# A change to a kernel

A Trainium2 kernel in raw Bass for eight cores. Each change is traced through the code before it is run; then its result is given, and at the end why.

## The inputs

From the reference program:

~~~python
D_MODEL = 1024
BATCH = 8
SEQ = 2048
DEPTH = 4
DEC_BATCH = 128
DEC_SEQ = 8
PAST_LEN = 16384
PAGE_SIZE = 128
POOL_WINDOWS = (2, 4, 8, 16)
N_POOL_GROUPS = len(POOL_WINDOWS)
POOL_GROUP_DIM = D_MODEL // 8
WIDTH_A = N_POOL_GROUPS * POOL_GROUP_DIM
POOL_BUF = max(POOL_WINDOWS) - 1
CHUNK = 128
N_SGU_HEADS = 8
SGU_HEAD_DIM = D_MODEL // N_SGU_HEADS
WIDTH_B = N_SGU_HEADS * SGU_HEAD_DIM
D_FF = 4 * D_MODEL
D_IN = WIDTH_A + 2 * WIDTH_B + 2 * D_MODEL
EPS = 1e-6
kernel_name = "pool_sgu_gated_hybrid_step"
def setup_inputs(seed: int = 0) -> dict:
    key = jax.random.key(seed)
    ks = jax.random.split(key, 24)
    f32 = jnp.float32
    def nrm(k, shape, scale):
        return jax.random.normal(k, shape, f32) * scale
    return {
        "x_prompt": nrm(ks[0], (BATCH, SEQ, D_MODEL), 1.0),
        "x_sample": nrm(ks[1], (DEC_BATCH, DEC_SEQ, D_MODEL), 1.0),
        "state_pool": nrm(ks[2], (DEPTH, DEC_BATCH, POOL_BUF, WIDTH_A), 1.0),
        "w_in": nrm(ks[3], (DEPTH, D_MODEL, D_IN), D_MODEL ** -0.5),
        "w_pool_grp": nrm(ks[4], (DEPTH, N_POOL_GROUPS, POOL_GROUP_DIM, POOL_GROUP_DIM), POOL_GROUP_DIM ** -0.5),
        "pool_scale": 1.0 + nrm(ks[5], (DEPTH, WIDTH_A), 0.1),
        "w_spatial": nrm(ks[6], (DEPTH, N_SGU_HEADS, CHUNK, CHUNK), 0.1),
        "b_spatial": 1.0 + nrm(ks[7], (DEPTH, N_SGU_HEADS, CHUNK), 0.1),
        "ln_v_g": 1.0 + nrm(ks[8], (DEPTH, WIDTH_B), 0.05),
        "ln_v_b": nrm(ks[9], (DEPTH, WIDTH_B), 0.02),
        "w_branch_a": nrm(ks[10], (DEPTH, WIDTH_A, D_MODEL), WIDTH_A ** -0.5),
        "w_branch_b": nrm(ks[11], (DEPTH, WIDTH_B, D_MODEL), WIDTH_B ** -0.5),
        "w_out": nrm(ks[12], (DEPTH, D_MODEL, D_MODEL), D_MODEL ** -0.5),
        "w_up": nrm(ks[13], (DEPTH, D_MODEL, D_FF), D_MODEL ** -0.5),
        "w_down": nrm(ks[14], (DEPTH, D_FF, D_MODEL), D_FF ** -0.5),
        "g_pre_mix": 1.0 + nrm(ks[15], (DEPTH, D_MODEL), 0.05),
        "g_post_mix": 1.0 + nrm(ks[16], (DEPTH, D_MODEL), 0.05),
        "g_pre_ffn": 1.0 + nrm(ks[17], (DEPTH, D_MODEL), 0.05),
        "g_post_ffn": 1.0 + nrm(ks[18], (DEPTH, D_MODEL), 0.05),
    }
~~~

## The kernel

This version passes the check below. Parts that the changes do not touch are left out, as marked.

~~~python
import numpy as np
from contextlib import ExitStack
import concourse.bass as bass
import concourse.mybir as mybir
from concourse.bass_utils import run_bass_kernel_spmd
F32 = mybir.dt.float32
BF16 = mybir.dt.bfloat16
I32 = mybir.dt.int32
AF = mybir.ActivationFunctionType
ALU = mybir.AluOpType
D = 1024
DIN = 4608
DFF = 4096
DEPTH = 4
NCORES = 8
SEQ = 2048
EPS = 1e-6
NTOK = SEQ + 128
TM = 768
B_TOK = [0, 768, 1536]
B_NT = [6, 6, 5]
B_NPR = [768, 768, 512]
C_A, C_U, C_V, C_GA, C_GB = 0, 512, 1536, 2560, 3584
NSLOT = 4
NSG = 5
NX = 3
NH = 5
ROT = 7
B_T, B_AUX = 6, 7
LAG = 12
AW = 896
LD = 16
NPHASE = 6 * DEPTH
LAST = NPHASE - 1
def is_ffn(p):
    return p % 6 >= 3
def blk(p):
    return p % 3
def mixno(p):
    return (p // 6) * 3 + p % 3
def nt(p):
    return B_NT[blk(p)]
def tiles_before(p):
    return (p // 3) * 17 + 6 * (p % 3)
def half_before(m):
    return (m // 3) * 17 + 6 * (m % 3)
def subs(p):
    return [(0, 384), (384, 128 * nt(p) - 384)]
def h_serial(p, i):
    return 17 + tiles_before(p) + i
def h_needed(p, i):
    return tiles_before(p) + i
def v_of(p, idx):
    return divmod(idx, nt(p))
def order(p):
    n = nt(p)
    out = []
    if is_ffn(p):
        out += [("up", i) for i in range(64)]
        for half in range(2):
            by_tile = p == LAST and half == 1
            for ks in range(2 if by_tile else 4):
                out += [("dn", half * n + i, ks) for i in range(n)]
            if by_tile:
                out += [("dn", n + i, ks) for i in range(n) for ks in (2, 3)]
        return out
    first = [("a", i) for i in range(8)]
    second = [("v", i) for i in range(2 * n)]
    out += second + first if p == 0 else first + second
    for k in range(16):
        out.append(("u", k))
        if k >= LAG:
            out.append(("sp", k - LAG))
        if k >= 8 and blk(p) == 0:
            out.append(("mg", k - 8))
    for k in range(18):
        if k < 16:
            out.append(("ga", k))
        if k >= 2:
            out.append(("ba", k - 2))
        if 16 - LAG + k < 16:
            out.append(("sp", 16 - LAG + k))
    for k in range(18):
        if k < 16:
            out.append(("gb", k))
        if k >= 2:
            out.append(("bb", k - 2))
    out += [("out", i) for i in range(2 * n)]
    return out
ORDER = [order(p) for p in range(NPHASE)]
PACE = {"a": 1.3, "v": 1.7, "u": 1.3, "sp": 0.0, "mg": 0.0, "ga": 0.4, "ba": 0.0, "gb": 1.3, "bb": 1.3, "out": 0.0,
        "up": 1.3, "dn": 0.6}
def steps_of(p):
    if p == 0:
        return 27
    n = nt(p - 1)
    if not is_ffn(p - 1):
        return n + 2 + 5 + 2 * (n - 1) + 4
    if p - 1 >= NPHASE - 3:
        return n + 2 + 3 + 2 * (n - 1) + 1
    return n + 2 + 6 + 2 * (n - 1) + 4 + n
def pace(g):
    if g[0] == "u" and g[1] >= LAG - 2:
        return 0.3
    return PACE[g[0]]
def spread(p, count, end=1.0):
    w = [pace(g) for g in ORDER[p]]
    total, acc, at, out = sum(w) * end, 0.0, 0, []
    for x in w:
        acc += x
        upto = min(count, int(count * acc / total + 1e-6))
        out.append(range(at, upto))
        at = upto
    if at < count:
        out[-1] = range(out[-1].start, count)
    return out
STEPS = [spread(p, steps_of(p), 0.9 if is_ffn(p) else 1.0) for p in range(NPHASE)]
def prep_layer(p):
    if p == 0:
        return 0
    return p // 6 + 1 if p % 6 == 5 and p < LAST else None
def prep_at(p):
    n = len(ORDER[p])
    out = [None] * n
    if prep_layer(p) is not None:
        first, pitch = (10, 2) if p == 0 else (16, 7)
        for k in range(10):
            out[first + pitch * k] = k
    return out
PREP = [prep_at(p) for p in range(NPHASE)]
BANK = {}
BEFORE = {}
def plan_banks():
    users = [None] * ROT
    users[B_T] = (0, "T", 16)
    b = 0
    for p in range(NPHASE):
        for g in ORDER[p]:
            if g[0] == "dn" and g[2] > 0:
                continue
            key = (p, g[0], g[1])
            if p == 0 and b == B_T:
                b = 0
            BANK[key] = b
            BEFORE[key] = users[b]
            users[b] = key
            b = (b + 1) % ROT
plan_banks()
def slab_order(p):
    if is_ffn(p):
        return [("up", s) for s in range(8)] + [("dn", s) for s in range(8)]
    a = ["a", "v0", "v1"] if p else ["v0", "v1", "a"]
    return [(x, 0) for x in a + ["u0", "u1", "ga0", "ba", "ga1", "gb0", "bb0", "gb1", "bb1", "out0", "out1"]]
SLABS = []
SLAB = {}
for _p in range(NPHASE):
    for _name in slab_order(_p):
        SLAB[(_p, *_name)] = len(SLABS)
        SLABS.append((_p, *_name))
def build():
    nc = bass.Bass("TRN2", target_bir_lowering=False)
    def din(name, shape):
        return nc.dram_tensor(name, shape, F32, kind="ExternalInput").ap()
    def dout(name, shape):
        return nc.dram_tensor(name, shape, F32, kind="ExternalOutput").ap()
    xp = din("xp", [SEQ, D])
    xs = din("xs", [128, D])
    sp_in = din("sp", [DEPTH, 240, 512])
    w_in = din("w_in", [DEPTH, D, DIN])
    w_pg = din("w_pg", [DEPTH, 4, 128, 128])
    pool_scale = din("pool_scale", [DEPTH, 512])
    w_sp = din("w_sp", [DEPTH, 8, 128, 128])
    b_sp = din("b_sp", [DEPTH, 1024])
    ln_g = din("ln_g", [DEPTH, 1024])
    ln_b = din("ln_b", [DEPTH, 1024])
    w_ba = din("w_ba", [DEPTH, 512, D])
# ... lines 177 to 180 left out
    g_pre_mix, g_post_mix, g_pre_ffn, g_post_ffn = [
        din(n, [DEPTH, D]) for n in ("g_pre_mix", "g_post_mix", "g_pre_ffn", "g_post_ffn")]
    c_ident = din("c_ident", [128, 128])
    c_tril = din("c_tril", [128, 128])
    c_bmask = din("c_bmask", [128, 128])
# ... lines 186 to 192 left out
    w_mg = nc.dram_tensor("w_mg", [DEPTH, 128, 4096], BF16, kind="Internal").ap()
    with ExitStack() as es:
        def sb(name, shape, dt):
            return es.enter_context(nc.sbuf_tensor(name, shape, dt))
        def sem(name):
            return es.enter_context(nc.semaphore(name))
        hT = sb("hT", [128, 8, NTOK], BF16)
        R = sb("R", [128, 32 * TM], BF16)
# ... lines 201 to 225 left out
        ident = sb("ident", [128, 128], F32)
        ident16 = sb("ident16", [128, 128], BF16)
        trilT = sb("trilT", [128, 128], F32)
        bmask = sb("bmask", [128, 128], F32)
# ... lines 230 to 247 left out
        ps = [es.enter_context(nc.psum_tensor(f"ps{i}", [128, 512], F32)) for i in range(8)]
# ... lines 249 to 271 left out
        post_in, pre_in = sem("post_in"), sem("pre_in")
        const_in, id_in, id16_in, rep_in, pst_in = (
            sem("const_in"), sem("id_in"), sem("id16_in"), sem("rep_in"), sem("pst_in"))
        wsp_in, bsb_in, bb_in, wpg_in = sem("wsp_in"), sem("bsb_in"), sem("bb_in"), sem("wpg_in")
        stg_in, lng_in, lnb_in = sem("stg_in"), sem("lng_in"), sem("lnb_in")
# ... lines 277 to 305 left out
        def act_a_count(p, idx):
            m = mixno(p)
            before = 24 * (m // 3) + 8 * (m % 3) + 8 * (m // 3)
            return before + idx + 1 + (2 * max(0, idx - 3) if blk(p) == 2 else 0)
        def slab_freed(k):
            p, name, s = SLABS[k]
            m, n = mixno(p), nt(p)
            if name == "up":
                return pe_done["up"], 64 * m + 8 * s + 8
            v = 2 * half_before(m)
            if name == "dn":
                half, ks = divmod(s, 4)
                return (pe_dnk, 6 * m + 3 * half + ks + 1) if ks < 3 else (pe_done["dn"], v + n * (half + 1))
            return {
                "a": (pe_done["a"], 8 * m + 8),
                "v0": (pe_done["v"], v + n),
                "v1": (pe_done["v"], v + 2 * n),
                "u0": (pe_done["u"], 16 * m + 8),
                "u1": (pe_done["u"], 16 * m + 16),
                "ga0": (pe_done["ga"], 16 * m + 8),
                "ga1": (pe_done["ga"], 16 * m + 16),
                "ba": (pe_done["ba"], 16 * m + 16),
                "gb0": (pe_done["gb"], 16 * m + 8),
                "gb1": (pe_done["gb"], 16 * m + 16),
                "bb0": (pe_done["bb"], 16 * m + 8),
                "bb1": (pe_done["bb"], 16 * m + 16),
                "out0": (pe_done["out"], v + n),
                "out1": (pe_done["out"], v + 2 * n),
            }[name]
        def slab_view(k):
            p, name, _ = SLABS[k]
            t = wslot[k % NSLOT]
            if name == "ba":
                return t[:, :].rearrange("p (k n) -> p k n", k=4)
            return t[:, :].rearrange("p (k n) -> p k n", k=8)
        def slab_source(k):
            p, name, s = SLABS[k]
            l = p // 6
            if name == "up":
                w, c0 = w_up[l], 512 * s
            elif name == "dn":
                w, c0 = w_down[l, 1024 * (s % 4):1024 * (s % 4 + 1), :], 512 * (s // 4)
            elif name == "ba" and blk(p):
                return w_mg[l].rearrange("p (k n) -> p k n", k=4)
            elif name == "ba":
                return w_ba[l].rearrange("(k p) n -> p k n", p=128)
            elif name[:2] == "bb":
                w, c0 = w_bb[l], 512 * int(name[-1])
            elif name[:3] == "out":
                w, c0 = w_out[l], 512 * int(name[-1])
            elif name == "a":
                w, c0 = w_in[l], C_A
            else:
                w, c0 = w_in[l], {"v": C_V, "u": C_U, "ga": C_GA, "gb": C_GB}[name[:-1]] + 512 * int(name[-1])
            return w.rearrange("(k p) n -> p k n", p=128)[:, :, c0:c0 + 512]
        def x_src(tile):
            return xs if tile == 16 else xp[128 * tile:128 * (tile + 1), :]
        def x_dst(tile):
            return ys if tile == 16 else yp[128 * tile:128 * (tile + 1), :]
        def tile_no(p, i):
            return 6 * blk(p) + i
        def lngcol(l, c):
            return pcB[:, l * 8 + c:l * 8 + c + 1]
        def pscol(l, g):
            return pcB[:, 32 + l * 4 + g:32 + l * 4 + g + 1]
        def sample_seqs(g, npr):
            return aext[:, g, LD + npr:LD + npr + 368].rearrange("p (q r) -> p q r", r=23)
        def hT_wait(e, serial):
            if serial < 6:
                e.wait_ge(dve_hT, serial + 1)
            elif serial < 17:
                e.wait_ge(act_hT, serial - 6 + 1)
            else:
                e.wait_ge(hT_in[serial % 17], 16 * (serial // 17))
        def htok_free(e, serial):
            old = serial - NH
            if old >= 17:
                e.wait_ge(hT_in[old % 17], 16 * (old // 17))
            elif old >= 0:
                e.wait_ge(pe_T, old + 1)
        def kind0(p):
            return not is_ffn(p)
        def part(q, s, part_name):
            n = nt(q)
            base = n + 2
            if part_name == "sq":
                return s if s < n else None
            if part_name == "rs":
                return 0 if s == n + 1 else None
            if part_name == "rs2":
                return 0 if not kind0(q) and s == base + 6 + 2 * (n - 1) + 2 else None
            if part_name == "h" and not kind0(q):
                first, pitch = base + 6 + 2 * (n - 1) + 3, 1
            else:
                first, pitch = base + {"p1": 0, "p2": 3, "st": 6, "h": 5}[part_name], 2
            i, off = divmod(s - first, pitch)
            return i if off == 0 and 0 <= i < n else None
        def makes_h(q):
            return q < NPHASE - 3
        def init_part(s, part_name):
            first1, first2 = {"sq": (0, 14), "rs": (7, 20), "h": (8, 21), "t": (9, 22)}[part_name]
            if part_name == "rs":
                return {first1: 0, first2: 1}.get(s)
            if first1 <= s < first1 + 6:
                return 6 + s - first1
            if first2 <= s < first2 + 5:
                return 12 + s - first2
            return None
        def tensor_program(pe):
            n_aux = [0]
            n_auxw = [0]
            def transpose_h(serial):
                q = serial % NH
                pv = ps[B_T][:, :].bitcast(BF16).rearrange("p (c t) -> p c t", c=8)
                if serial > 0:
                    hT_wait(pe, serial - 1)
                pe.wait_ge(dve_h, serial + 1)
                if serial == 0:
                    pe.wait_ge(id16_in, 16)
                last = None
                for c in range(8):
                    last = pe.transpose(out=pv[:, c, :], in_=htok[q][:, c * 128:(c + 1) * 128], identity=ident16[:])
                last.then_inc(pe_T, 1)
            def aux_free():
                if n_aux[0]:
                    pe.wait_ge(dve_aux, n_aux[0])
                n_aux[0] += 1
            def prep(l, k):
                if k == 9:
                    aux_free()
                    pe.wait_ge(wpg_in, 16 * (l + 1))
                    pv = ps[B_AUX][:, 0:256].bitcast(BF16)
                    for gg in range(4):
                        last = pe.transpose(out=pv[:, gg * 128:(gg + 1) * 128], in_=wpg[:, gg, :], identity=ident16[:])
                    last.then_inc(pe_aux, 1)
                    return
                if k == 0:
                    if l == 0:
                        aux_free()
                        pe.wait_ge(pst_in, 32)
                        pe.wait_ge(id_in, 16)
                        pe.transpose(out=ps[B_AUX][:, 0:48], in_=stage[2][0:48, 0:128],
                                     identity=ident[0:48, 0:48]).then_inc(pe_aux, 1)
                    return
                h0 = 4 * ((k - 1) % 2)
                aux_free()
                last = None
                if k <= 2:
                    pe.wait_ge(wsp_in, 16 * (l + 1))
                    for hh in range(4):
                        last = pe.transpose(out=ps[B_AUX][:, hh * 128:(hh + 1) * 128],
                                            in_=stage[0][:, (h0 + hh) * 128:(h0 + hh + 1) * 128], identity=ident[:])
                elif k <= 4:
                    if l == 0:
# ... lines 460 to 472 left out
            def sample_state(l, hh):
                aux_free()
                pe.wait_ge(stg_in, 32 * (l + 1))
                stg = stage[2][:, :].rearrange("p (a f) -> p a f", a=2)
                last = None
                for g in range(4):
                    last = pe.transpose(out=ps[B_AUX][:, g * 128:g * 128 + 120], in_=stg[0:120, hh, g * 128:(g + 1) * 128],
                                        identity=ident[0:120, 0:120])
                last.then_inc(pe_aux, 1)
            def a_outputs(p, which):
# ... lines 483 to 494 left out
                last.then_inc(pe_aux, 1)
            for p in range(NPHASE):
                l, m, n, t0 = p // 6, mixno(p), nt(p), B_TOK[blk(p)]
                sub = subs(p)
# ... lines 499 to 501 left out
                def need_h(i):
                    while hT_seen[0] < i:
                        hT_seen[0] += 1
                        hT_wait(pe, h_needed(p, hT_seen[0]))
                slab_seen = set()
                def slab(name, s=0):
                    k = SLAB[(p, name, s)]
                    if k not in slab_seen:
                        pe.wait_ge(slab_in[k % NSLOT], 16 * (k // NSLOT + 1))
                        slab_seen.add(k)
                    return slab_view(k)
                for pos, g in enumerate(ORDER[p]):
                    kind, idx = g[0], g[1]
                    if kind != "dn" or g[2] == 0:
                        key = (p, kind, idx)
                        bank = ps[BANK[key]]
                        if BEFORE[key] is not None:
                            free_sem, free_val = bank_read(BEFORE[key])
                            pe.wait_ge(free_sem, free_val)
# ... lines 521 to 529 left out
                    elif kind == "v":
                        half, i = v_of(p, idx)
                        if p == 0 and idx == 0:
                            for first in range(4):
                                transpose_h(first)
                        if p == 0 and half == 0 and 0 < i < 3:
                            transpose_h(i + 3)
# ... lines 537 to 620 left out
                    else:
# ... lines 622 to 632 left out
                        elif i == n - 1:
                            last.then_inc(pe_dnk, 1)
                    if samp and not is_ffn(p):
                        if g == ("a", 1) or g == ("a", 3):
                            sample_state(l, idx // 2)
                        if g == ("v", 1) or g == ("v", 5):
                            a_outputs(p, idx // 4)
                    for s in STEPS[p][pos]:
                        if p == 0:
                            serial = init_part(s, "t")
                            if serial is not None:
                                transpose_h(serial)
                    if PREP[p][pos] is not None:
                        prep(prep_layer(p), PREP[p][pos])
        def prep_aux_count(l):
            return 10 + 13 * l
        def scalar_program(act):
            def square0(i, serial_wait=None):
                c = act_c["sq0"]
                if c:
                    act.wait_ge(act_sq0, c)
                act.activation(out=sqj[:, :], in_=oT[:, i, :], func=AF.Square,
                               accum_out=ssq[:, i:i + 1]).then_inc(act_sq0, 1)
                act_c["sq0"] += 1
            act_c = {"sq0": 0}
            def copy_h(serial):
                pv = ps[B_T][:, :].bitcast(BF16).rearrange("p (c t) -> p c t", c=8)
                tile = serial % 17
                act.wait_ge(pe_T, serial + 1)
                act.activation(out=hT[:, :, tile * 128:(tile + 1) * 128], in_=pv, func=AF.Copy).then_inc(act_hT, 1)
            def boundary(q, s):
                tb = tiles_before(q)
                i = part(q, s, "sq")
                if i is not None:
                    if tb + i:
                        act.wait_ge(act_sq, tb + i)
                    if tb and i == 0:
                        act.wait_ge(act_st, min(tb, tiles_before(NPHASE - 3)))
                    if i == 0:
                        act.wait_ge(*bank_read((q, "dn" if is_ffn(q) else "out", 2 * nt(q) - 1)))
                    if q == 0 and i == 0:
                        act.wait_ge(act_sq0, 17)
                    act.activation(out=sqj[:, :], in_=oT[:, i, :], func=AF.Square,
                                   accum_out=ssq[:, i:i + 1]).then_inc(act_sq, 1)
                if not makes_h(q):
                    return
                i = part(q, s, "st")
                if i is not None:
                    act.wait_ge(dve_p2, tb + i + 1)
                    if i:
# ... lines 683 to 685 left out
                    tile = tile_no(q, i)
                    dst = ms[:, tile:tile + 1] if kind0(q) else ssq[:, i:i + 1]
                    act.activation(out=sqj[:, :], in_=oT[:, i, :], func=AF.Square, accum_out=dst).then_inc(act_st, 1)
            def out_free(p, i):
                if p == 0:
                    act.wait_ge(dve_h, 12 + i + 1 if i < 5 else 12)
                    return
                q = p - 1
                if i < nt(q):
                    act.wait_ge(x_out[i], 16 * stores(q, i))
                    if makes_h(q):
                        act.wait_ge(dve_h, h_serial(q, i) + 1)
                        act.wait_ge(act_st, tiles_before(q) + i + 1)
                else:
                    act.wait_ge(x_out[i], 16 * stores(q - 1, i))
            for p in range(NPHASE):
# ... lines 702 to 716 left out
                for pos, g in enumerate(ORDER[p]):
# ... lines 718 to 720 left out
                    if kind == "a":
# ... lines 722 to 736 left out
                        if samp and n0 + N > npr:
# ... lines 738 to 744 left out
                            act.activation(out=stage[1][:, j * 128:(j + 1) * 128], in_=bank[:, o0:o0 + 128],
                                           func=AF.Copy).then_inc(act_a, 1)
                        if idx == 7 and not samp:
                            act.wait_ge(act_a, act_a_count(p, 7))
                            act.wait_ge(act_head, m + 1)
# ... lines 750 to 781 left out
                    elif kind in ("ga", "gb"):
                        N = sub[idx % 2][1]
# ... lines 784 to 805 left out
                    elif kind == "dn" and g[2] == 3:
# ... lines 807 to 812 left out
                        if p == LAST:
# ... lines 814 to 820 left out
                            if half == 1:
# ... lines 822 to 824 left out
                                act.activation(out=rr[:, i:i + 1], in_=rrl[:, i:i + 1], func=AF.Exp,
                                               scale=-0.5).then_inc(act_fr, 1)
                    for s in STEPS[p][pos]:
                        if p == 0:
                            serial = init_part(s, "sq")
                            if serial is not None:
                                i = serial % 6
                                act.wait_ge(x0_in[i], 32 if serial < 12 else 48)
                                square0(i)
                            serial = init_part(s, "t")
                            if serial is not None:
                                copy_h(serial)
                        else:
                            boundary(p - 1, s)
        def stores(q, i):
            return sum(1 for p in range(q + 1) if i < nt(p))
        def vector_program(v):
            own = [0]
            def mark(inst):
                inst.then_inc(dve_own, 1)
                own[0] += 1
                return own[0]
            n_aux = [0]
            def aux_ready():
                n_aux[0] += 1
                v.wait_ge(pe_aux, n_aux[0])
# ... lines 851 to 868 left out
            def newton_free():
                v.wait_ge(dve_own, own[0])
                if rs_n[0]:
                    v.wait_ge(dve_rs, rs_n[0])
            def rsqrt_plain(n):
                newton_free()
                mark(v.tensor_scalar(out=nra[:, 0:n], in0=ssq[:, 0:n], scalar1=1.0 / 1024.0, scalar2=EPS,
                                     op0=ALU.mult, op1=ALU.add))
                newton(n, rr[:, 0:n], dve_rs)
                rs_n[0] += 1
            def eps_term(q):
                n, t0 = nt(q), 6 * blk(q)
                v.wait_ge(act_st, tiles_before(q - 3) + n)
                v.wait_ge(dve_own, own[0])
                k = mark(v.tensor_scalar(out=epsq[:, 0:n], in0=ms[:, t0:t0 + n], scalar1=1.0 / 1024.0, scalar2=EPS,
                                         op0=ALU.mult, op1=ALU.add))
                v.wait_ge(dve_own, k)
                mark(v.scalar_tensor_tensor(out=epsq[:, 0:n], in0=epsq[:, 0:n], scalar=EPS, in1=epsq[:, 0:n],
                                            op0=ALU.mult, op1=ALU.mult))
            def rsqrt_eps(n):
                newton_free()
                mark(v.scalar_tensor_tensor(out=nra[:, 0:n], in0=ssq[:, 0:n], scalar=1.0 / 1024.0, in1=epsq[:, 0:n],
                                            op0=ALU.mult, op1=ALU.add))
                newton(n, rr[:, 0:n], dve_rs)
                rs_n[0] += 1
            def h_of_input(serial, i):
                htok_free(v, serial)
                v.scalar_tensor_tensor(out=htok[serial % NH][:, :], in0=oT[:, i, :], scalar=rr[:, i:i + 1], in1=g_pre[:],
                                       op0=ALU.mult, op1=ALU.mult).then_inc(dve_h, 1)
            def boundary(q, s):
                tb, n = tiles_before(q), nt(q)
                if part(q, s, "rs") is not None:
                    if kind0(q):
                        v.wait_ge(act_sq, tb + n)
                        rsqrt_plain(n)
                    else:
                        eps_term(q)
                        v.wait_ge(act_sq, tb + n)
                        rsqrt_eps(n)
                i = part(q, s, "p1")
                if i is not None:
                    if i == 0:
                        v.wait_ge(dve_rs, rs_n[0])
                        v.wait_ge(post_in, 16 * (q // 3 + 1))
                    v.scalar_tensor_tensor(out=oT[:, i, :], in0=oT[:, i, :], scalar=rr[:, i:i + 1], in1=g_post[:],
                                           op0=ALU.mult, op1=ALU.mult).then_inc(dve_p1, 1)
                i = part(q, s, "p2")
                if i is not None:
                    v.wait_ge(dve_p1, tb + i + 1)
                    v.wait_ge(x_in[(tb + i) % NX], 16 * ((tb + i) // NX + 1))
                    v.tensor_tensor(out=oT[:, i, :], in0=oT[:, i, :], in1=xin[(tb + i) % NX][:], op=ALU.add).then_inc(dve_p2, 1)
                if not makes_h(q):
                    return
                if part(q, s, "rs2") is not None:
                    v.wait_ge(act_st, tb + n)
                    rsqrt_plain(n)
                i = part(q, s, "h")
                if i is not None:
                    serial = h_serial(q, i)
                    htok_free(v, serial)
                    if i == 0:
                        v.wait_ge(pre_in, 16 * (q // 3 + 2))
                        if not kind0(q):
                            v.wait_ge(dve_rs, rs_n[0])
                    if kind0(q):
                        v.wait_ge(dve_p2, tb + i + 1)
                        v.tensor_tensor(out=htok[serial % NH][:, :], in0=oT[:, i, :], in1=g_pre[:], op=ALU.mult).then_inc(dve_h, 1)
# ... lines 936 to 973 left out
            def sample_state(hh):
                aux_ready()
                for g in range(4):
                    dst = sample_seqs(g, 512)[:, hh * 8:(hh + 1) * 8, 0:15]
                    inst = v.tensor_copy(out=dst, in_=ps[B_AUX][:, g * 128:g * 128 + 120].rearrange("p (q r) -> p q r", r=15))
                inst.then_inc(dve_aux, 1)
            def a_outputs(which):
                aux_ready()
                if which == 0:
                    v.tensor_copy(out=stage[2][0:15, 0:512], in_=ps[B_AUX][0:15, :]).then_inc(dve_aux, 1)
                else:
                    v.tensor_copy(out=stage[1][:, 512:1024], in_=ps[B_AUX][:, :]).then_inc(dve_aux, 1)
# ... lines 986 to 989 left out
                def E(off, length):
                    if kind == "p":
                        return aext[:, g, LD + c0 + off:LD + c0 + off + length]
                    return sample_seqs(g, npr)[:, :, 15 + off:15 + off + length]
                def Tm(t, off, length):
                    if kind == "p":
                        return t[:, 15 + off:15 + off + length]
                    return t[:, 0:368].rearrange("p (q r) -> p q r", r=23)[:, :, 15 + off:15 + off + length]
# ... lines 998 to 1023 left out
            def pooling(p):
# ... lines 1025 to 1029 left out
                for seg in segs:
# ... lines 1031 to 1037 left out
                    for gA, gB in ((3, 2), (1, 0)):
                        if own[0]:
                            v.wait_ge(dve_own, own[0])
                        A = pool_chain(p, gA, seg, tmpA[0], tmpA[1], t3A)
                        B = pool_chain(p, gB, seg, tmpB[0], tmpB[1], t3B)
                        a = b = True
                        while a or b:
                            if a:
                                a = next(A, "end") != "end"
                                if a:
                                    yield
                            if b:
                                b = next(B, "end") != "end"
                                if b:
                                    yield
            def v_finish(p):
                l, m, n = p // 6, mixno(p), nt(p)
                samp = blk(p) == 2
                v.wait_ge(dve_vst, 2 * half_before(m) + 2 * n)
                for i in range(n):
                    mark(v.bn_aggr(out=vmv[:, i, :], in_=vstats[:, i, :, :].rearrange("p a s -> p (a s)")))
                newton_free()
                mark(v.tensor_scalar(out=nra[:, 0:n], in0=vmv[:, 0:n, 1], scalar1=EPS, scalar2=None, op0=ALU.add))
                newton(n, vrs[:, 0:n], dve_rs)
                rs_n[0] += 1
                v.wait_ge(dve_rs, rs_n[0])
                v.scalar_tensor_tensor(out=vnm[:, 0:n], in0=vmv[:, 0:n, 0], scalar=-1.0, in1=vrs[:, 0:n], op0=ALU.mult,
                                       op1=ALU.mult).then_inc(dve_vnm, 1)
                v.wait_ge(dve_vnm, m + 1)
                for i in range(n - samp):
                    v.tensor_scalar(out=B3[:, i, :], in0=B3[:, i, :], scalar1=vrs[:, i:i + 1], scalar2=vnm[:, i:i + 1],
                                    op0=ALU.mult, op1=ALU.add).then_inc(dve_vn, 1)
            v.wait_ge(pre_in, 16)
            for i in range(6):
                v.wait_ge(act_rr0, i + 1)
                h_of_input(i, i)
                copy_h0(v, i)
            for p in range(NPHASE):
                l, m, n = p // 6, mixno(p), nt(p)
                sub = subs(p)
                npr = B_NPR[blk(p)]
                samp = blk(p) == 2
                vb = 2 * half_before(m)
                pool = None if is_ffn(p) else pooling(p)
                pool_left = [pool is not None]
                def pool_ops(k):
                    for _ in range(k):
                        if pool_left[0] and next(pool, "end") == "end":
                            pool_left[0] = False
                            v.memset(t3B[:, 15:16], 0.0).then_inc(dve_dT, 1)
                for pos, g in enumerate(ORDER[p]):
                    kind, idx = g[0], g[1]
                    if kind != "dn":
                        bank = ps[BANK[(p, kind, idx)]]
                    if kind == "v":
                        half, i = v_of(p, idx)
                        v.wait_ge(act_v, vb + idx + 1)
                        src = stage[0] if samp and i == n - 1 else B3[:, i, :]
                        v.bn_stats(out=vstats[:, i, half, :], in_=src[:, half * 512:(half + 1) * 512]).then_inc(dve_vst, 1)
                        if p:
                            pool_ops(3)
                        if idx == 2 * n - 1:
                            if p:
                                pool_ops(100)
                            v_finish(p)
                    elif kind == "u":
                        if p == 0:
                            pool_ops(3)
                    elif kind == "gb":
                        if samp and idx == 4:
                            v.wait_ge(act_vs, 2 * (l + 1))
                            v.wait_ge(lng_in, 16 * (l + 1))
                            k = mark(v.tensor_tensor(out=stage[0][:, :], in0=stage[0][:, :], in1=stage[1][:], op=ALU.mult))
                            v.wait_ge(dve_own, k)
                            v.wait_ge(lnb_in, 16 * (l + 1))
                            v.tensor_tensor(out=stage[0][:, :], in0=stage[0][:, :], in1=stage[2][:], op=ALU.add).then_inc(
                                dve_svs, 1)
                    elif kind == "sp":
                        h, nn = divmod(idx, 2)
                        n0, N = sub[nn]
                        npt = N // 128 - (samp and nn == 1)
                        v.wait_ge(pe_done["sp"], 16 * m + idx + 1)
                        if idx == 0:
                            v.wait_ge(dve_aux, prep_aux_count(l))
                        pv = bank[:, 0:npt * 128].rearrange("p (a t) -> p a t", a=npt)
                        k = mark(v.scalar_tensor_tensor(out=pv, in0=pv, scalar=lngcol(l, h),
                                                        in1=Cm[:, h, :].unsqueeze(1).broadcast_to([128, npt, 128]),
                                                        op0=ALU.mult, op1=ALU.add))
                        if npt * 128 < N:
                            pv = bank[:, npt * 128:N]
                            k = mark(v.scalar_tensor_tensor(out=pv, in0=pv, scalar=lngcol(l, h), in1=Cs[:, h, :],
                                                            op0=ALU.mult, op1=ALU.add))
                        v.wait_ge(dve_own, k)
                        v.wait_ge(act_u, 16 * m + idx + 1)
                        v.tensor_tensor(out=B0[:, h, n0:n0 + N], in0=B0[:, h, n0:n0 + N], in1=bank[:, 0:N],
                                        op=ALU.mult).then_inc(dve_sp, 1)
                    elif kind == "ba":
                        j, nn = divmod(idx, 2)
                        n0, N = sub[nn]
                        v.wait_ge(pe_done["ba"], 16 * m + idx + 1)
                        v.wait_ge(act_ga, 16 * m + idx + 1)
                        v.tensor_tensor(out=B2[:, j, n0:n0 + N], in0=bank[:, 0:N], in1=sgring[(32 * m + idx) % NSG][:, 0:N],
                                        op=ALU.mult).then_inc(dve_ba, 1)
                    elif kind == "bb":
                        j, nn = divmod(idx, 2)
                        n0, N = sub[nn]
                        v.wait_ge(pe_done["bb"], 16 * m + idx + 1)
                        v.wait_ge(act_gb, 16 * m + idx + 1)
                        k = mark(v.tensor_tensor(out=bank[:, 0:N], in0=bank[:, 0:N],
                                                 in1=sgring[(32 * m + 16 + idx) % NSG][:, 0:N], op=ALU.mult))
                        v.wait_ge(dve_own, k)
                        v.tensor_tensor(out=B2[:, j, n0:n0 + N], in0=B2[:, j, n0:n0 + N], in1=bank[:, 0:N],
                                        op=ALU.add).then_inc(dve_bb, 1)
                    elif kind == "up":
                        j, nn = divmod(idx, 2)
                        n0, N = sub[nn]
                        v.wait_ge(act_up, 64 * m + idx + 1)
                        v.tensor_tensor(out=fT[:, j, n0:n0 + N], in0=fT[:, j, n0:n0 + N], in1=fT[:, j, n0:n0 + N],
                                        op=ALU.mult).then_inc(dve_sq, 1)
                    elif kind == "dn" and p == LAST and idx >= n and g[2] == 3:
                        finish(v, idx - n)
                    if samp and not is_ffn(p):
                        if g == ("a", 1) or g == ("a", 3):
                            sample_state(idx // 2)
                        if g == ("v", 1) or g == ("v", 5):
                            a_outputs(idx // 4)
                    for s in STEPS[p][pos]:
                        if p == 0:
                            b = init_part(s, "rs")
                            if b is not None:
                                v.wait_ge(act_sq0, 12 if b == 0 else 17)
                                v.wait_ge(act_rr0, 6)
                                rsqrt_plain(6 - b)
                            serial = init_part(s, "h")
                            if serial is not None:
                                if serial in (6, 12):
                                    v.wait_ge(dve_rs, rs_n[0])
                                h_of_input(serial, serial % 6)
                        else:
                            boundary(p - 1, s)
                    if PREP[p][pos] is not None:
                        prep(prep_layer(p), PREP[p][pos])
                    if p == LAST and g == ("up", 63):
                        eps_term(p)
        def copy_h0(v, serial):
            pv = ps[B_T][:, :].bitcast(BF16).rearrange("p (c t) -> p c t", c=8)
            v.wait_ge(pe_T, serial + 1)
            v.tensor_copy(out=hT[:, :, serial * 128:(serial + 1) * 128], in_=pv).then_inc(dve_hT, 1)
        def last_x(i):
            return xin[i] if i < NX else stage[i - NX]
        def finish(v, i):
            n = nt(LAST)
            v.wait_ge(act_fq, n + i + 1)
            v.tensor_tensor(out=nry[:, i:i + 1], in0=ssq[:, i:i + 1], in1=ssq2[:, i:i + 1], op=ALU.add).then_inc(dve_fsum, 1)
            v.wait_ge(dve_fsum, i + 1)
            v.scalar_tensor_tensor(out=nra[:, i:i + 1], in0=nry[:, i:i + 1], scalar=1.0 / 1024.0, in1=epsq[:, i:i + 1],
                                   op0=ALU.mult, op1=ALU.add).then_inc(dve_fs, 1)
            finish_tile(v, i)
        def finish_tile(v, i):
            tb = tiles_before(LAST)
            v.wait_ge(act_fr, i + 1)
            if i == 0:
                v.wait_ge(post_in, 16 * (LAST // 3 + 1))
            v.scalar_tensor_tensor(out=oT[:, i, :], in0=oT[:, i, :], scalar=rr[:, i:i + 1], in1=g_post[:], op0=ALU.mult,
                                   op1=ALU.mult).then_inc(dve_p1, 1)
            v.wait_ge(dve_p1, tb + i + 1)
            v.wait_ge(xl_in[i], 16)
            v.tensor_tensor(out=oT[:, i, :], in0=oT[:, i, :], in1=last_x(i)[:], op=ALU.add).then_inc(dve_p2, 1)
        dve_fsum = sem("dve_fsum")
        def gpsimd_program(pool):
            for k, (p, name, s) in enumerate(SLABS):
                if k >= NSLOT:
                    free_sem, free_val = slab_freed(k - NSLOT)
                    pool.wait_ge(free_sem, free_val)
                    if SLABS[k - NSLOT][1] == "ba" and blk(SLABS[k - NSLOT][0]) == 0:
                        pool.wait_ge(mg_out, 16 * (p // 6 + 1))
                if name == "ba" and blk(p) == 1:
                    pool.wait_ge(mg_out, 16 * (p // 6 + 1))
                pool.dma_start(out=slab_view(k), in_=slab_source(k)).then_inc(slab_in[k % NSLOT], 16)
                if name == "gb0" and blk(p) == 0:
                    pool.wait_ge(act_mg, 8 * (p // 6) + 8)
                    pool.dma_start(out=w_mg[p // 6], in_=wslot[SLAB[(p, "ba", 0)] % NSLOT][:, :]).then_inc(mg_out, 16)
                if p == 0 and k == 0:
                    pool.dma_start(out=ident16[:], in_=c_ident).then_inc(id16_in, 16)
                    pool.wait_ge(x0_in[3], 16)
                if p == 0 and k == 2:
                    pool.dma_start(out=rep16[:], in_=c_rep).then_inc(rep_in, 16)
                if (p == 0 and k == 3) or (prep_layer(p) and (name, s) == ("up", 0)):
                    l = prep_layer(p)
                    if l:
                        pool.wait_ge(pe_aux, prep_aux_count(l - 1) + 4)
                        pool.wait_ge(pe_done["mg"], 8 * l)
                    pool.dma_start(out=bb16[:], in_=ln_b[l:l + 1, :].broadcast_to([128, 1024])).then_inc(bb_in, 16)
                    pool.dma_start(out=wpg[:], in_=w_pg[l].rearrange("g c d -> c g d")).then_inc(wpg_in, 16)
        def sync_program(sp):
            def load_x(q, i):
                tb = tiles_before(q) + i
                if tb >= NX:
                    sp.wait_ge(dve_p2, tb - NX + 1)
                tile = tile_no(q, i)
                if q >= 3:
                    sp.wait_ge(x_out[i], 16 * stores(q - 3, i))
                sp.dma_start(out=xin[tb % NX][:], in_=(x_src if q < 3 else x_dst)(tile)).then_inc(x_in[tb % NX], 16)
            def store_x(q, i):
                sp.wait_ge(dve_p2, tiles_before(q) + i + 1)
                sp.dma_start(out=x_dst(tile_no(q, i)), in_=oT[:, i, :]).then_inc(x_out[i], 16)
            def transpose_h(q, i):
                serial = h_serial(q, i)
                tile = tile_no(q, i)
                sp.wait_ge(dve_h, serial + 1)
                sp.dma_start_transpose(out=hT[:, :, tile * 128:(tile + 1) * 128], in_=htok[serial % NH][:, :]).then_inc(
                    hT_in[tile], 16)
            def rows(half):
                l, ffn = divmod(half, 2)
                if half:
                    sp.wait_ge(dve_p1, 17 * half)
                sp.dma_start(out=g_post[:], in_=(g_post_ffn if ffn else g_post_mix)[l:l + 1, :].broadcast_to(
                    [128, 1024])).then_inc(post_in, 16)
                if half < 7:
                    sp.wait_ge(dve_h, 17 + 17 * half)
                    src = g_pre_mix[l + 1:l + 2, :] if ffn else g_pre_ffn[l:l + 1, :]
                    sp.dma_start(out=g_pre[:], in_=src.broadcast_to([128, 1024])).then_inc(pre_in, 16)
            def prep_loads(l):
                if l:
                    sp.wait_ge(svs_out, 16 * l)
                    sp.wait_ge(sps_out, 256 * l)
                    sp.wait_ge(dve_svs, l)
                sp.dma_start(out=stage[0][:].rearrange("p (h s) -> p h s", h=8),
                             in_=w_sp[l].rearrange("h t s -> t h s")).then_inc(wsp_in, 16)
                sp.dma_start(out=stage[1][:], in_=b_sp[l:l + 1, :].broadcast_to([128, 1024])).then_inc(bsb_in, 16)
            def sample_loads(l):
                if l:
                    sp.wait_ge(dve_svs, l)
                else:
                    sp.wait_ge(dve_aux, 1)
                stg = stage[2][:, :].rearrange("p (a f) -> p a f", a=2)
                for hh in range(2):
                    sp.dma_start(out=stg[0:120, hh, :], in_=sp_in[l, hh * 120:(hh + 1) * 120, :]).then_inc(stg_in, 16)
                sp.dma_start(out=sps[l, :, 0:7, :],
                             in_=sp_in[l].rearrange("(q r) f -> q r f", r=15)[:, 8:15, :]).then_inc(old_out, 16)
            def sample_stores(l):
                base = prep_aux_count(l)
                sp.wait_ge(dve_aux, base + 3)
                sp.dma_start(out=spp[l], in_=stage[2][0:15, 0:512]).then_inc(spp_out, 16)
                sp.wait_ge(dve_aux, base + 4)
                for q in range(16):
                    sp.dma_start(out=sps[l, q, 7:15, :], in_=stage[1][q * 8:(q + 1) * 8, 512:1024]).then_inc(sps_out, 16)
                sp.wait_ge(sps_out, 256 * (l + 1))
                sp.dma_start(out=stage[1][:], in_=ln_g[l:l + 1, :].broadcast_to([128, 1024])).then_inc(lng_in, 16)
                sp.wait_ge(spp_out, 16 * (l + 1))
                sp.dma_start(out=stage[2][:], in_=ln_b[l:l + 1, :].broadcast_to([128, 1024])).then_inc(lnb_in, 16)
            sp.dma_start(out=oT[:, 0, :], in_=x_src(0)).then_inc(x0_in[0], 16)
            sp.dma_start(out=g_pre[:], in_=g_pre_mix[0:1, :].broadcast_to([128, 1024])).then_inc(pre_in, 16)
            for i in range(1, 6):
                if i == 4:
                    sp.wait_ge(slab_in[0], 16)
                sp.dma_start(out=oT[:, i, :], in_=x_src(i)).then_inc(x0_in[i], 16)
            sp.dma_start(out=ident[:], in_=c_ident).then_inc(id_in, 16)
            sp.dma_start(out=trilT[:], in_=c_tril).then_inc(const_in, 16)
            sp.dma_start(out=bmask[:], in_=c_bmask).then_inc(const_in, 16)
# ... lines 1298 to 1305 left out
            for i in range(NX):
                load_x(0, i)
            for p in range(1, NPHASE):
                q, l = p - 1, p // 6
                if p % 6 == 1:
# ... lines 1311 to 1316 left out
                for i in range(n):
# ... lines 1318 to 1323 left out
                    elif q + 1 < LAST:
                        load_x(q + 1, i + NX - n)
                    if makes_h(q) and not is_ffn(q) and i:
                        transpose_h(q, i - 1)
                if makes_h(q):
                    for i in range(n) if is_ffn(q) else (n - 1,):
                        transpose_h(q, i)
                if q % 3 == 2:
# ... lines 1332 to 1355 left out
_CONSTS = None
def _consts():
    global _CONSTS
    if _CONSTS is None:
# ... lines 1360 to 1370 left out
        _CONSTS = dict(c_ident=ident, c_tril=tril, c_bmask=bmask, c_rep=rep, c_invcnt=invcnt)
    return _CONSTS
_NC = None
def kernel(x_prompt, x_sample, state_pool, w_in, w_pool_grp, pool_scale, w_spatial, b_spatial,
# ... lines 1375 to 1378 left out
    if _NC is None:
        _NC = build()
# ... lines 1381 to 1404 left out
~~~

## The check

Each version is built for the chip and then run in the instruction-level simulator with its race detector on. The run must end, and the outputs must be finite and agree with the reference within bounds. A version can fail by a data race, a semaphore race, a deadlock, NaN or inf, wrong values, a read of memory that it has not written, or a refusal by the build. The simulator fills memory that was never written with NaN and refuses most reads of bytes that still belong to an earlier tile.

## Change 1, to the kernel above

~~~diff
--- before.py
+++ after.py
@@ -98,7 +98,7 @@
         return n + 2 + 5 + 2 * (n - 1) + 4
     if p - 1 >= NPHASE - 3:
         return n + 2 + 3 + 2 * (n - 1) + 1
-    return n + 2 + 6 + 2 * (n - 1) + 4 + n
+    return n + 2 + 8 + 2 * (n - 1) + 3 + n
 def pace(g):
     if g[0] == "u" and g[1] >= LAG - 2:
         return 0.3
@@ -114,7 +114,7 @@
     if at < count:
         out[-1] = range(out[-1].start, count)
     return out
-STEPS = [spread(p, steps_of(p), 0.9 if is_ffn(p) else 1.0) for p in range(NPHASE)]
+STEPS = [spread(p, steps_of(p), 0.8 if is_ffn(p) else 1.0) for p in range(NPHASE)]
 def prep_layer(p):
     if p == 0:
         return 0
@@ -393,11 +393,11 @@
             if part_name == "rs":
                 return 0 if s == n + 1 else None
             if part_name == "rs2":
-                return 0 if not kind0(q) and s == base + 6 + 2 * (n - 1) + 2 else None
+                return 0 if not kind0(q) and s == base + 8 + 2 * (n - 1) + 2 else None
             if part_name == "h" and not kind0(q):
-                first, pitch = base + 6 + 2 * (n - 1) + 3, 1
+                first, pitch = base + 8 + 2 * (n - 1) + 3, 1
             else:
-                first, pitch = base + {"p1": 0, "p2": 3, "st": 6, "h": 5}[part_name], 2
+                first, pitch = base + {"p1": 0, "p2": 3, "st": 8, "h": 5}[part_name], 2
             i, off = divmod(s - first, pitch)
             return i if off == 0 and 0 <= i < n else None
         def makes_h(q):
@@ -1095,14 +1095,11 @@
                         src = stage[0] if samp and i == n - 1 else B3[:, i, :]
                         v.bn_stats(out=vstats[:, i, half, :], in_=src[:, half * 512:(half + 1) * 512]).then_inc(dve_vst, 1)
                         if p:
-                            pool_ops(3)
+                            pool_ops(2)
                         if idx == 2 * n - 1:
-                            if p:
-                                pool_ops(100)
                             v_finish(p)
                     elif kind == "u":
-                        if p == 0:
-                            pool_ops(3)
+                        pool_ops(100 if idx == 15 else 2 if p else 3)
                     elif kind == "gb":
                         if samp and idx == 4:
                             v.wait_ge(act_vs, 2 * (l + 1))
@@ -1205,6 +1202,7 @@
             v.tensor_tensor(out=oT[:, i, :], in0=oT[:, i, :], in1=last_x(i)[:], op=ALU.add).then_inc(dve_p2, 1)
         dve_fsum = sem("dve_fsum")
         def gpsimd_program(pool):
+            pool.dma_start(out=ident16[:], in_=c_ident).then_inc(id16_in, 16)
             for k, (p, name, s) in enumerate(SLABS):
                 if k >= NSLOT:
                     free_sem, free_val = slab_freed(k - NSLOT)
@@ -1218,7 +1216,6 @@
                     pool.wait_ge(act_mg, 8 * (p // 6) + 8)
                     pool.dma_start(out=w_mg[p // 6], in_=wslot[SLAB[(p, "ba", 0)] % NSLOT][:, :]).then_inc(mg_out, 16)
                 if p == 0 and k == 0:
-                    pool.dma_start(out=ident16[:], in_=c_ident).then_inc(id16_in, 16)
                     pool.wait_ge(x0_in[3], 16)
                 if p == 0 and k == 2:
                     pool.dma_start(out=rep16[:], in_=c_rep).then_inc(rep_in, 16)
~~~

### Trace

1. The hunks, in order.
 - `steps_of`, last return: boundary steps after an FFN phase go from n+2+6+2(n-1)+4+n to n+2+8+2(n-1)+3+n.
 - `STEPS`: in FFN phases the steps are spread over 0.8 of the weight instead of 0.9.
 - `part`: "st" starts at base+8 instead of base+6, for both kinds of boundary. For FFN boundaries "rs2" and "h" move by 2. This touches oT, sqj, ssq, ms, rr, htok, act_st, dve_h.
 - Vector program: pooling advances by 2 at each "v" for p>0, no longer finishes before `v_finish`, advances by 2 at each "u" and finishes at u15. This touches tmpA, tmpB, t3A, t3B, aext, dve_own, dve_dT.
 - gpsimd: the ident16 DMA moves ahead of slab 0. This touches id16_in.

2. Does every shifted step still fall inside the count? Take an FFN boundary with n=6, so base=8. The count is 6+2+8+10+3+6=35, steps 0..34. "st" runs 16,18,..,26, rs2 is at 8+8+10+2=28, and h first=29, so h runs 29..34. The last h is exactly the last step. With n=5, base=7: the count is 5+2+8+8+3+5=31; st 15..23, rs2 25, h 26..30. Nothing is dropped.

3. "st" also moves for mixer boundaries, whose count is untouched: n+2+5+2(n-1)+4. For n=6 that is 27, steps 0..26; st runs 16..26. For n=5: 24, steps 0..23; st 15..23. The last one fits with no spare step. The boundaries with no h (q ≥ 21) return at `if not makes_h(q)` before st, and their p2 ends at base+3+2(n-1), the last step of their count.

4. Could ACT wait on its own later act_st? `out_free` waits `act_st, tiles_before(q) + i + 1` before oT[i] is rewritten. In mixer phases pace("out") is 0.0, so acc reaches total at the last "bb" (the 1e-6 covers rounding) and every step precedes the first "out". In an FFN phase with n=6 the weights are 64·1.3=83.2 plus 48·0.6=28.8, 112 in all; 0.8 of it is 89.6. The missing 6.4 past the ups is 10.7 groups, so all steps are placed by the 11th "dn" group. Half 0 with ks=3 is groups 19 to 24. With n=5: 107.2·0.8=85.76, reached at the 5th dn, while ks=3 starts at the 16th. So st and h precede the evictions in program order.

5. Do the data orders survive the shift? st waits `act.wait_ge(dve_p2, tb + i + 1)`; p2 is at base+3+2i, five steps before. rs2 waits `act_st, tb + n`, two steps after the last st. rs2 overwrites rr, which p1 read: p2 waits dve_p1, st waits dve_p2, rs2 waits act_st, so that read has finished. st writes ssq for FFN boundaries; rsqrt_eps read it before p1 could start. The first h waits dve_rs after rs2. For mixer boundaries h waits dve_p2 and only reads oT, so a later st on ACT reads the same unchanged oT. Lines 683-685 are left out; they are not altered.

6. Can SP and DVE lock? At an FFN boundary h waits `htok_free`, meaning hT_in of serial-5. For an FFN q the transposes are issued in order after the store loop: the h of i=5 needs the transpose of i=0, which needs only `dve_h` of i=0. The h of i=0 needs pre_in 16·(q//3+2). For q=3 that is 48, met by rows(1) after dve_h 34, which is all of q ≤ 2. That is earlier work. Part of `sync_program` is left out, so the place of the prep loads is not visible.

7. eps_term(q) waits `act_st, tiles_before(q - 3) + n`. For q=23 that is the end of q=20, whose st steps are all in phase 21; it is called after up 63 of phase 23. For q=3 it needs 6, from q=0, whose steps sit in phase 1. Both stand before their wait.

8. Pooling. Does it always finish? For n=6 the new calls number 12·2+15·2+100=154, against 12·3+100=136 before. For n=5: 20+30+100=150 against 130. For p=0: 15·3+100 against 48. The memset with `then_inc(dve_dT, 1)` therefore still happens once per mixer phase.

9. Who waits for dve_dT? The waiting lines are left out. The consumer of pooled values would be "ba", which in ORDER follows all sixteen u groups; in phase 0 the passing code already spreads pooling across u. At u15 DVE has printed behind it the sp groups up to 2, whose waits on other engines are pe_done["sp"] and act_u on earlier groups. No printed wait there needs "ba", so no cycle shows.

10. v_finish now lies between pool steps. Could the dve_own counts cross? `mark` returns a running total and waits use that total; all increments come from DVE, whose queue the Trainium skill (engine queue depths) calls strict FIFO. A chain resuming after v_finish waits for a value already passed or still exact. Boundary steps with marks were interleaved with chains at v already. v_finish writes vmv, nra, vrs, vnm, B3 and the scratch of `newton`, each behind `newton_free` or a named semaphore.

11. Could pooling scratch or output overlap what u or sp writes? Where tmpA, t3A and the pooled output live is left out. Phase 0 runs pooling during u, after v_finish, while ACT fills B0 and sp starts reading B3, so for the prompt segment that overlap is already exercised. For block 2 the stages hold other data during u (ln_g, ln_b), but stage[1] and stage[2] were also live during v, where pooling ran before. `pool_chain` shows views of aext and of the given temporaries only.

12. aext reuse: the next phase's "a" writes come after that phase's ba, bb and out work. out depends on B2, hence on ba. The wait inside the ACT "a" code is left out. sample_state in phase 2 is later on DVE than phase 1's pooling, with many dve_own waits between.

13. ident16: the moved DMA is the only one on id16_in; PE waits `id16_in, 16` at serial 0. It casts fp32 to bf16, which the Trainium skill (DMA) permits from GpSimd only, and it stays there. `pool.wait_ge(x0_in[3], 16)` still follows slab 0, while SP's wait on slab_in[0] needs only slab 0, so no cycle forms.

14. Weighing: the counts fit exactly, every moved wait has its producer earlier, and no new operand or buffer appears. The riskiest access is pooling running alongside u and sp for blocks 1 and 2; `pool_ops(100 if idx == 15 ...)` finishes it before any "ba" group in ORDER, with dve_dT behind the memset. What remains is unseen aliasing or an unseen ACT wait. The forecast is a pass.

Verdict before the run: it passes the check (chance of passing: 86 in 100).

### Result

The version passed the check.

## Why change 1 passed

A near version deadlocked:

~~~text
DeadlockException: Deadlock detected!
simulate(): machine quiescent with 5 timeline(s) still parked — deadlock:
  Core 0: ACT waits for an instruction of its own.
  Core 0: ACT is stuck at I-25599 (EventSemaphore, just before kernel.py:811): act_st (Sem151) is 16 and must be >= 17. ACT I-25606 (Activation, kernel.py:688) would add 1, but comes 7 instructions after this wait, on the same engine; 102 more instructions would add to it.
  Core 0: PL is stuck at I-37978 (EventSemaphore, just before kernel.py:1214): pe_dnk (Sem114) is 3 and must be >= 4. PE I-4229 (Matmult, kernel.py:629) would add 1, but comes 8 instructions after I-4221, where PE is stuck; 68 more instructions would add to it.
[cut]
~~~

From that version to this one:

~~~diff
--- before.py
+++ after.py
@@ -115,5 +115,5 @@
         out[-1] = range(out[-1].start, count)
     return out
-STEPS = [spread(p, steps_of(p), 0.9 if is_ffn(p) else 1.0) for p in range(NPHASE)]
+STEPS = [spread(p, steps_of(p), 0.8 if is_ffn(p) else 1.0) for p in range(NPHASE)]
 def prep_layer(p):
     if p == 0:
~~~

The place most likely to break is ACT's own program order in an FFN phase. `out_free` makes ACT wait `act_st, tiles_before(q) + i + 1` before oT is rewritten, and the matching "st" increment comes from ACT too, at a step that `STEPS` places. The rule, from the code, is that the step must be emitted before the wait.

The change moves "st" to base+8. For q=2 (five tiles) tile 4's "st" becomes step 23, the last of 24. In phase 3 the "up" groups weigh 83.2 and each "dn" group 0.6. With `0.9` the total is 100.8. At the 23rd "dn" group, half 0 tile 4 with ks=3, 24·97/100.8 gives 23 steps, 0 to 22, and step 22 itself is emitted after that group's wait, so 22 steps, 0 to 21, stand before it. Step 23 falls only at the 30th group. So ACT waited for count 17 (12+4+1) with 16 posted, and the message says the increment comes 7 instructions after the wait on the same engine. PL's wait for `pe_dnk` 4 follows likely from the same stall, with PE held in half 1.

With `0.8` the total is 89.6, and all steps are out by the 11th group, before ks=3 starts at the 19th. The passing original kept `0.9` but had "st" at base+6, so tile 4 was step 21, among the 22 steps that stand before the wait.

On a chip. No chip run of this version is shown, and a pass in the simulator leaves that open.

The trace in hindsight. Step 4 decided it: it named the `out_free` wait on act_st, and its counts recompute (89.6, 11th group, ks=3 at 19 to 24; for n=5 85.76, 5th group, 16th). Step 3 had the exact last step, 23. Step 14 named pooling as the riskiest access, while the near version's run points to step 4. Steps 6, 9, 11 and 12 rested partly on left-out lines (`sync_program`, the dve_dT waiters, pooling's buffers, the "a" waits), and the `out_free` call itself is left out. The pass settles for the simulator that pooling across u neither races nor stalls and that dve_dT is met.

To carry over. When steps spread over a phase are moved later, recompute at each wait whose increment the same engine issues in those steps how many steps have been emitted by then, for each tile count, including the last step.
